# A change to a kernel

A Trainium2 kernel in raw Bass. Each change is traced through the code before it is run; then its result is given, and at the end why.

## The inputs

From the reference program:

~~~python
D_MODEL = 1024
BATCH = 1
SEQ = 256
DEPTH = 2
DEC_BATCH = 8
DEC_SEQ = 1
PAST_LEN = 2048
PAGE_SIZE = 128
N_BRANCH = 4
BRANCH_W = D_MODEL // N_BRANCH
RWKV_N = 64
RWKV_H = BRANCH_W // RWKV_N
RWKV_W_LORA = 32
RWKV_A_LORA = 32
RWKV_G_LORA = 64
RWKV_COLS = 3 * BRANCH_W + RWKV_W_LORA + RWKV_A_LORA + RWKV_G_LORA
RWKV_GN_EPS = 64e-5
ML_DH = 64
ML_H = BRANCH_W // ML_DH
ML_CONV = 4
GLA_H = 4
GLA_DV = BRANCH_W // GLA_H
GLA_DK = GLA_DV // 2
GLA_LORA = 16
GLA_TAU = 16.0
RG_BLOCKS = 4
RG_BW = BRANCH_W // RG_BLOCKS
RG_CONV = 4
RG_C = 8.0
CHUNK = 64
D_FF = 2816
N_EXPERTS = 8
TOP_K = 2
N_DENSE = (DEPTH + 1) // 2
N_MOE = DEPTH // 2
DN_ALPHA = (2 * DEPTH) ** 0.25
DN_BETA = (8 * DEPTH) ** -0.25
LN_EPS = 1e-5
IN_SIZES = (
    RWKV_COLS,
    2 * BRANCH_W,
    BRANCH_W,
    BRANCH_W,
    ML_H,
    ML_H,
    GLA_H * GLA_DK,
    GLA_H * GLA_DK,
    BRANCH_W,
    BRANCH_W,
    GLA_LORA,
    BRANCH_W,
    BRANCH_W,
    N_BRANCH * D_MODEL,
)
~~~

The reference program's inputs, by name, type and shape:

~~~text
x_prompt: float32 [1, 256, 1024]
x_sample: float32 [8, 1, 1024]
state_rwkv_shift: float32 [2, 8, 896]
state_rwkv_S: float32 [2, 8, 4, 64, 64]
state_mlstm_conv: float32 [2, 8, 3, 512]
state_mlstm_C: float32 [2, 8, 4, 64, 64]
state_mlstm_n: float32 [2, 8, 4, 64]
state_mlstm_m: float32 [2, 8, 4]
state_gla_S: float32 [2, 8, 4, 32, 64]
state_rglru_conv: float32 [2, 8, 3, 256]
state_rglru_h: float32 [2, 8, 256]
w_in: float32 [2, 1024, 7320]
b_in: float32 [2, 7320]
rwkv_mu: float32 [2, 896]
rwkv_w0: float32 [2, 256]
rwkv_w_up: float32 [2, 32, 256]
rwkv_a0: float32 [2, 256]
rwkv_a_up: float32 [2, 32, 256]
rwkv_g_up: float32 [2, 64, 256]
rwkv_k_k: float32 [2, 256]
rwkv_k_a: float32 [2, 256]
rwkv_r_k: float32 [2, 4, 64]
rwkv_ln_w: float32 [2, 256]
rwkv_ln_b: float32 [2, 256]
mlstm_conv_w: float32 [2, 4, 512]
mlstm_conv_b: float32 [2, 512]
mlstm_norm_w: float32 [2, 256]
gla_alpha_up: float32 [2, 16, 128]
gla_alpha_b: float32 [2, 128]
gla_norm_w: float32 [2, 256]
rglru_conv_w: float32 [2, 4, 256]
rglru_conv_b: float32 [2, 256]
rglru_wa: float32 [2, 4, 64, 64]
rglru_ba: float32 [2, 256]
rglru_wx: float32 [2, 4, 64, 64]
rglru_bx: float32 [2, 256]
rglru_lambda: float32 [2, 256]
w_branch: float32 [2, 4, 256, 1024]
w_out: float32 [2, 1024, 1024]
ln1_g: float32 [2, 1024]
ln1_b: float32 [2, 1024]
ffn_wg: float32 [1, 1024, 2816]
ffn_wu: float32 [1, 1024, 2816]
ffn_wd: float32 [1, 2816, 1024]
moe_router: float32 [1, 1024, 8]
moe_router_b: float32 [1, 8]
moe_wg: float32 [1, 8, 1024, 2816]
moe_wu: float32 [1, 8, 1024, 2816]
moe_wd: float32 [1, 8, 2816, 1024]
ln2_g: float32 [2, 1024]
ln2_b: float32 [2, 1024]
~~~

## The kernel

This version passes the check below. Parts that the changes do not touch are left out, as marked.

~~~python
from contextlib import ExitStack
import numpy as np
import concourse.bass as bass
from concourse import mybir
F32 = mybir.dt.float32
F32R = mybir.dt.float32r
I32 = mybir.dt.int32
U32 = mybir.dt.uint32
ALU = mybir.AluOpType
ACT = mybir.ActivationFunctionType
AX_X = mybir.AxisListType.X
P = 128
D = 1024
KT = D // P
DEPTH = 2
TP, TD = 256, 8
T = TP + TD
FF = 2816
NE = 8
CH = 64
NC = TP // CH
ALPHA = (2 * DEPTH) ** 0.25
LN_EPS = 1e-5
TR, TK, TV, TLO, TMI, TMQ, TMK, TMV, TGQ, TGK, TMO, TGV, TGG, TRX, TRY = 0, 2, 4, 6, 7, 8, 10, 12, 14, 15, 16, 18, 20, 22, 24
NU = 26
NG = 32
NM = NU + NG
# ... lines 28 to 31 left out
GR = 8
RG, ML, GL, RW = 3, 1, 2, 0
FC = FF // 256
FT = FF // P
# ... lines 36 to 49 left out
    at, = (gate for gate, name in TAILS.items() if name == tail)
# ... lines 51 to 96 left out
HI_SLOT = [0, 1, 2, 3] * 7 + [0, 1, 2] * 2 + [0, 1, 2, 3] * 8
# ... lines 98 to 102 left out
    at = 0
# ... lines 104 to 110 left out
NPAR = _cols()
# ... lines 112 to 118 stand in the diff
        at += n
    return at
NCON = _const_cols()
def constants():
# ... lines 123 to 125 left out
    def put(name, m):
        c[:m.shape[0], CC[name]:CC[name] + m.shape[1]] = m
    b64, b16 = s // 64 == t // 64, s // 16 == t // 16
    put("ident", np.eye(P))
    put("bo", b64 * 1.0)
# ... lines 131 to 136 stand in the diff
    put("mlo", -1.0 * (b64 & ~b16 & (t < s)))
    put("i64", 1.0 * (i[:, None] % 64 == np.arange(64)[None]))
    put("neg", np.where(s <= t, 0.0, -1e30))
# ... lines 140 to 142 left out
    put("reset", np.tile(1.0 * (np.arange(TP) % CH != 0), (P, 1)))
    put("ones", np.ones((P, TP)))
    put("tri", 1.0 * (s < t))
    put("iota", np.tile(np.arange(P), (P, 1)))
    return c
class Steps:
    def __init__(self, nc, ctx, engine, table):
        self.engine = engine
        self.first, self.count, self.sem, self.fired, self.seen = {}, {}, {}, {}, {}
        for name, n in table:
            g = self.group(name, n)
            if g not in self.sem:
                self.sem[g] = ctx.enter_context(nc.semaphore(f"{g}_{engine}"))
# ... lines 156 to 161 left out
    def step(self, name, i=0):
        if RECORD:
            self.seen[name] = self.seen.get(name, 0) + 1
            return self.scratch, 1
        g, first = self.first[name]
        assert self.fired[g] % self.count[g] == first + i, (self.engine, name, i, self.fired[g], self.count[g], first)
        self.fired[g] += 1
        return self.sem[g], 1
    def at(self, name, l, i=0):
        if RECORD:
            return self.scratch, 1
        g, first = self.first[name]
        return self.sem[g], l * self.count[g] + first + i + 1
RECORD = False
PE_TABLE = (
# ... lines 177 to 180 left out
    ("gt.dy", 1), ("n2.var", 1), ("rw.wa", 1), ("rw.g", 1), ("rw.ksum", 1),
    ("rw.bonus", 1), ("rd.dsa", 1), ("rd.dy", 1), ("rw.turn", 1), ("rw.bk", 2),
# ... lines 183 to 189 stand in the diff
    ("rg.sqrt", 1), ("ml.silu", 1), ("ml.exps", 1), ("ml.og", 1), ("gate.tile", 32),
    ("ml.d", 4), ("ml.abs", 1), ("n1.sq", 1), ("n1.sqrt", 1), ("gl.og", 1),
# ... lines 192 to 199 stand in the diff
    ("rg.var", 1), ("rg.out", 1), ("ml.conv", 1), ("ml.rows", 1), ("ml.qk", 1),
    ("ml.dec_rows", 1), ("ml.gcol", 1), ("mg.up", 32), ("ml.sd", 4), ("ml.kw", 4),
# ... lines 202 to 204 left out
    ("rw.mixed", 1), ("gt.kv", 1), ("gt.dec", 1), ("gt.dq", 1), ("gt.dy", 1), ("n2.centred", 1),
    ("n2.var", 1), ("gt.branch", 1), ("rw.sg", 1), ("rw.rk", 1), ("rw.ksum", 1),
    ("rw.bonus", 1), ("rw.cum", 1), ("rw.ops", 1), ("rd.dx", 1), ("rd.sa", 1), ("rd.vk", 1), ("rd.dec", 1), ("rd.dr", 1),
# ... lines 208 to 215 stand in the diff
def mid(ap, n):
    return ap.unsqueeze(1).broadcast_to([ap.shape[0], n, ap.shape[1]])
def program(nc, A, O):
    with ExitStack() as ctx:
        where, end = {}, [SBUF_FIRST]
        def sb(name, shape, dt=F32, at=None):
# ... lines 222 to 225 left out
        def sem(name):
            return ctx.enter_context(nc.semaphore(name))
        pe_of = Steps(nc, ctx, "pe", PE_TABLE)
        act_of = Steps(nc, ctx, "act", ACT_TABLE)
        dve_of = Steps(nc, ctx, "dve", DVE_TABLE)
# ... lines 231 to 233 left out
        act_link, dve_link, tail_link = sem("act_link"), sem("dve_link"), sem("tail_link")
        hi_done, lo_done, x_hi, x_lo = sem("hi_done"), sem("lo_done"), sem("x_hi"), sem("x_lo")
        const_in, router_in, x_in = sem("const_in"), sem("router_in"), sem("x_in")
        par_in, layer_in = sem("par_in"), sem("layer_in")
        ml_state_in, gl_state_in, rw_state_in = sem("ml_state_in"), sem("gl_state_in"), sem("rw_state_in")
        state_out, decoded_out = sem("state_out"), sem("decoded_out")
        slot_in = [sem(f"slot_in{i}") for i in range(XSLOTS)]
        logits_done, rows_turned, rows_hi, rows_lo = sem("logits_done"), sem("rows_turned"), sem("rows_hi"), sem("rows_lo")
        top_known, top_exp, masked, ranked = sem("top_known"), sem("top_exp"), sem("masked"), sem("ranked")
        rounds_known, rows_begun = sem("rounds_known"), sem("rows_begun")
        placed, place_ready, placeT_pe, placeT_ready = sem("placed"), sem("place_ready"), sem("placeT_pe"), sem("placeT_ready")
        rows_gathered, rows_kept = sem("rows_gathered"), sem("rows_kept")
        gathered, gather_kept, gather_split = sem("gathered"), sem("gather_kept"), sem("gather_split")
# ... lines 247 to 252 stand in the diff
        con = sb("con", [P, NCON])
        par = sb("par", [P, NPAR])
        half = sb("half", [P, NPAR])
# ... lines 256 to 258 left out
        X = sb("X", [P, KT, T])
        V8 = sb("V8", [P, KT, T])
        small = sb("small", [P, 612])
        count_i = sb("count_i", [1, 4], I32)
        SQ8 = sb("SQ8", [P, KT, T])
        BIG = sb("BIG", [P, (NU + GR + KT) * T])
# ... lines 265 to 271 left out
        WH = sb("WH", [P, AHEAD, SLOT], F32R, at=where["BIG"])
# ... lines 273 to 291 left out
        MG = BIG[:, (NU + GR) * T:(NU + GR + KT) * T].rearrange("p (n t) -> p n t", t=T)
        mA = ctx.enter_context(nc.psum_tensor("mA", [P, 4, 512], F32))
        mW = ctx.enter_context(nc.psum_tensor("mW", [P, 4, 512], F32))
# ... lines 295 to 301 stand in the diff
            return pc(name, i, lo, hi, half)
# ... lines 303 to 320 left out
        n0 = sm(2, TD)
# ... lines 322 to 327 left out
        lam4 = sm(2)
# ... lines 329 to 405 left out
        YE = ar(D)
        PGT = ar(2, T)
# ... lines 408 to 411 left out
        class Weight:
# ... lines 413 to 428 left out
            def lo(self, half):
                return lo_done, 2 * self.split + half + 1
# ... lines 431 to 442 left out
        of_pair, of_up, of_out, of_ffn = {}, {}, {}, []
        for l in range(DEPTH):
            for n, item in enumerate(PAIRS):
                if item[0] == "u":
                    source, user = A["w_in"][l, item[1] // 2], pe_of.at("u.tile", l, 2 * n + 1)
                else:
                    _, g, q = item
# ... lines 450 to 463 left out
        def halves_of(ap, half):
            return ap[:, SLOT // 2 * half:SLOT // 2 * half + SLOT // 2]
        def landed(m, j):
            k = j % XSLOTS
# ... lines 468 to 473 stand in the diff
            eng.wait_ge(rounds_known, 1)
            return eng.value_load(count_i[0:1, 0:1], min_val=NE // 2 - 1, max_val=3 * (NE // 2) - 1)
        @block.sync
        def _(sp):
            sp.dma_start(X[:, :, :], A["x"]).then_inc(x_in, 16)
            for i, w in enumerate(weights):
                if w.freed:
                    sp.wait_ge(*w.freed)
                sp.dma_start(w.raw, w.source).then_inc(slot_in[w.slot], 16)
                if i == 1:
                    sp.dma_start(con[:, :], A["const"]).then_inc(const_in, 16)
            def load_expert(m, row, j):
                sp.wait_ge(*used(m, j - XSLOTS))
                if j in (XSLOTS, PAIR):
                    sp.sem_inc(rows_begun, 1)
                sp.dma_start(expert_slot(j), A["moe"][bass.ds(row + ROW[j % PAIR], 1), :, :].rearrange("a p n -> (a p) n"))\
                    .then_inc(slot_in[j % XSLOTS], 16)
            sp.wait_ge(decoded_out, 16 * DECODED * DEPTH)
            for j in range(XSLOTS):
                load_expert(0, 0, j)
            tail = last_pair(sp)
# ... lines 495 to 497 left out
                    load_expert(m, rows[j // PAIR], j)
# ... lines 499 to 515 stand in the diff
                    pool.dma_start(dst, A[src][l]).then_inc(layer_in, 16)
# ... lines 517 to 528 left out
        numbers, emptied = {}, []
# ... lines 530 to 536 left out
        for l in range(DEPTH):
            tiles = gates = ups = 0
# ... lines 539 to 559 left out
        def pair_of(kind, l, i=0):
# ... lines 561 to 563 left out
        def acc(kind, l, i):
            return mA[:, numbers[kind, l, i] % 4, 0:T]
        def ff_acc(c, i):
            return (mW, mA)[c % 2][:, i, 0:T]
        def filler(work, table):
            def fill(point):
                for _ in range(table.get(point, 0)):
                    next(work)
                if point == "rest":
# ... lines 573 to 578 stand in the diff
                act.wait_ge(*used(m, hi_user_before(j)))
                nact.activation(WH[:, HI_SLOT[j % PAIR], :], expert_slot(j), ACT.Copy).then_inc(weights_hi, 1)
            def keep_rows(n, part):
                act.wait_ge(rows_gathered, 2 * n + (part + 1))
                nact.activation(YE[:, 512 * part:512 * part + 512], mW[:, 3 - part, :], ACT.Copy).then_inc(rows_kept, 1)
# ... lines 584 to 599 left out
            tail = last_pair(act)
# ... lines 601 to 605 left out
            def experts(m, last):
                for u in range(2):
# ... lines 608 to 643 left out
                    nact.activation(YE, WF[:, 0:1024], ACT.Copy).then_inc(down_kept, 1)
# ... lines 645 to 650 left out
        def _(act):
            nact = nc.scalar
            linked = [0]
            def link(ins):
                linked[0] += 1
                ins.then_inc(act_link, 1)
# ... lines 657 to 662 stand in the diff
            act.wait_ge(x_in, 16)
            for half in range(2):
                round_x(half)
            for l in range(DEPTH):
                act.wait_ge(par_in, 16 * (l + 1))
                if l:
                    act.wait_ge(state_out, 16 * STORES * l)
                    act.wait_ge(decoded_out, 16 * DECODED * l)
                act.wait_ge(*dve_of.at("u.half", l))
                def squares(name, tiles):
                    act.wait_ge(*dve_of.at(f"{name}.centred", l))
                    nact.activation(OT[:, tiles, :], OO[:, tiles, :], ACT.Square).then_inc(*act_of.step(f"{name}.sq"))
# ... lines 675 to 679 left out
                def tail(gate):
# ... lines 681 to 699 left out
                def streamed():
                    u = gate = split = 0
                    for n, item in enumerate(PAIRS):
# ... lines 703 to 711 left out
                        for q in range(2):
# ... lines 713 to 717 left out
                            else:
# ... lines 719 to 721 left out
                                nact.activation(GT[:, gate % GR, :], acc("gate", l, gate), ACT.Tanh, scale=0.5,
                                                bias=hc("bgate", KT * item[1] + 2 * item[2] + q))\
# ... lines 724 to 844 left out
                store(O["rS"][l], SS[:, :, NC, :])
# ... lines 846 to 869 stand in the diff
                    w = of_ffn[i]
# ... lines 871 to 873 left out
                    nact.activation(w.rounded, w.raw, ACT.Copy).then_inc(hi_done, 2)
                if l == 0:
                    act.wait_ge(*dve_of.at("rw.branch", l))
# ... lines 877 to 895 left out
        def moe_vector(dve, v, link, linked):
            MUL, ADD, SUB, MAX, EQ = ALU.mult, ALU.add, ALU.subtract, ALU.max, ALU.is_equal
# ... lines 898 to 965 left out
            tail = last_pair(dve)
# ... lines 967 to 969 left out
                    ins = v.tensor_scalar(PL[:, i, :], C("iota"), RANK[:, i, bass.ds(n, 1)], None, EQ)
# ... lines 971 to 975 left out
# ... lines 976 to 984 stand in the diff
                                XEH[:, u, 4 * part:4 * part + 4, :].bitcast(F32), SUB).then_inc(gather_split, 1)
# ... lines 986 to 994 left out
            dve.sem_inc(scatter_added, 1)
# ... lines 996 to 1035 left out
            with dve.Fori(0, tail) as m:
                experts(m, False)
# ... lines 1038 to 1044 stand in the diff
            v = nc.vector
            linked = [0, 0]
            def link(ins):
                linked[0] += 1
                links[0] += 1
                own = linked[0]
                ins.then_inc(dve_link, 1)
                between[0](f"link{links[0]}")
                dve.wait_ge(dve_link, own)
            def done(ins, name, i=0):
                ins.then_inc(*dve_of.step(name, i))
                dve.wait_ge(*dve_of.at(name, layer[0], i))
            layer, links, between = [0], [0], [None]
            MUL, ADD, SUB, MAX = ALU.mult, ALU.add, ALU.subtract, ALU.max
# ... lines 1059 to 1188 left out
            def streamed():
                l, up, n, behind = layer[0], 0, 0, []
                for item in STREAM:
# ... lines 1192 to 1210 left out
                    _, g, q2 = item
# ... lines 1212 to 1228 left out
            def head_norm(fill, name, tiles, eps):
                l = layer[0]
                fill(f"{name}.mean")
                dve.wait_ge(*pe_of.at(f"{name}.mean", l))
                done(v.tensor_tensor(OO[:, tiles, :], OO[:, tiles, :], mW[:, 0:2, 0:T], SUB), f"{name}.centred")
                fill(f"{name}.var")
                dve.wait_ge(*pe_of.at(f"{name}.var", l))
                done(v.tensor_scalar(OT[:, tiles, :], mW[:, 2:4, 0:T], eps, None, ADD), f"{name}.var")
                fill(f"{name}.sqrt")
                dve.wait_ge(*act_of.at(f"{name}.sqrt", l))
                link(v.reciprocal(OT[:, tiles, :], OT[:, tiles, :]))
# ... lines 1240 to 1246 stand in the diff
                fill = filler(streamed(), DVE_FILL)
                links[0], between[0] = 0, fill
# ... lines 1249 to 1260 stand in the diff
                dve.wait_ge(*act_of.at("u.tile", l, 1))
# ... lines 1262 to 1314 left out
                v.tensor_tensor_scan(row(0), C("ones", TP, 4), f[:, 0:TP], 0.0, MUL, ADD)
# ... lines 1316 to 1488 left out
                    v.tensor_tensor(QT, NB[:, :, 0:P], mid(C("ident"), 4), ADD)
# ... lines 1490 to 1528 left out
                done(v.tensor_tensor(rr, OO[:, 0:2, :], GG, MUL), "rw.branch")
                fill("rest")
                def split_ffn(i):
# ... lines 1532 to 1560 stand in the diff
                        for q in range(2):
                            ins = v.scalar_tensor_tensor(FTH[:, c % 2, q, :], FTH[:, c % 2, q, :], 1.0,
                                                         ff_acc(c, q), ADD, MUL)
                        link(ins)
                        dve.wait_ge(*pe_of.at("ff.part", l, 2 * c + 1))
# ... lines 1566 to 1568 left out
                        tiles = slice(2 * c, 2 * c + 2)
                        link(v.tensor_copy(HH[:, tiles, :], HF[:, c % 2, :, :]))
                        v.tensor_tensor(HL[:, tiles, :], HF[:, c % 2, :, :], HH[:, tiles, :].bitcast(F32), SUB)\
                            .then_inc(*dve_of.step("ff.hl", c))
                        split_ffn(2 * c + 3)
                    split_ffn(2 * FC + 2)
                    for p in range(4):
# ... lines 1576 to 1595 stand in the diff
                n = P if i < 2 else TD
# ... lines 1597 to 1603 left out
            ones = C("ones", P)
# ... lines 1605 to 1613 left out
            tail = last_pair(pe)
# ... lines 1615 to 1618 left out
                    ins = nc.tensor.transpose(mW[:, 2, P * i:P * i + m], PG[0:m, i, :], C("ident", m, m))
# ... lines 1620 to 1633 left out
                    ins = nc.tensor.transpose(mW[:, 3 - part, P * k:P * k + P], YE[:, f:f + P], C("ident"))
                ins.then_inc(gathered, 1)
            def scatter(n, i, placed):
                pe.wait_ge(scatter_added, n * 4 + (i // 2 + 1))
                for q in range(2):
                    mm(mW[:, 2 + q, 0:T], YE[:, P * (i + q):P * (i + q) + P], placed).then_inc(scattered, 1)
# ... lines 1640 to 1646 left out
            def experts(m, last):
                for u in range(2):
# ... lines 1649 to 1654 left out
                            ins = nc.tensor.transpose(mA[:, 2 + b, P * q:P * q + P], HT[:, b, P * q:P * q + P], C("ident"))
                        ins.then_inc(hidden_turned, 1)
                    def down(c):
# ... lines 1658 to 1662 left out
                        wh, wl = WH[:, HI_SLOT[j], :], expert_low(j)
# ... lines 1664 to 1669 left out
                    def gate_up(c, part):
# ... lines 1671 to 1674 left out
                        wh, wl = WH[:, HI_SLOT[j], :], expert_low(j)
# ... lines 1676 to 1704 left out
            with pe.Fori(tail, tail + 1) as m:
# ... lines 1706 to 1716 stand in the diff
                return nc.tensor.matmul(out, w, x, start=start, stop=stop, skip_group_check=True)
            def turn(out, x, n=P):
                return nc.tensor.transpose(out, x, C("ident", n, n))
            def free(n):
                if n >= 4:
                    pe.wait_ge(*emptied[n - 4])
# ... lines 1723 to 1730 stand in the diff
                    yield
            def split_tile(kind, l, i, w, q, name):
                free(numbers[kind, l, i])
                wh, wl = (x.rearrange("p (k n) -> p k n", k=KT)[:, :, P * q:P * q + P] for x in (w.rounded, w.low))
                for k in range(KT):
                    if q == 0 and k % 4 == 0:
                        pe.wait_ge(*w.lo(k // 4))
# ... lines 1738 to 1742 left out
            def plain_pair(kind, name, l, i0, w, x):
                pe.wait_ge(*w.landed)
# ... lines 1745 to 1762 stand in the diff
                        return mA[:, numbers[name, l, k] % 4, :]
# ... lines 1764 to 1819 left out
                def streamed():
                    n = up = 0
                    for item in STREAM:
                        if item[0] in ("u", "gate"):
                            w = of_pair[l, n]
                            kind, i0 = ("u", 2 * n) if item[0] == "u" else ("gate", 2 * n - NU)
                            if n < PLAIN:
# ... lines 1827 to 1833 stand in the diff
                            continue
                        if item[0] == "tail":
                            yield from tail_of(item[1])
                            continue
                        _, g, q2 = item
                        w = of_up[l, g]
                        if q2 == 0:
                            pe.wait_ge(*w.landed)
                            pe.wait_ge(*dve_of.at({RG: "rg.out", ML: "mt.branch", GL: "gt.branch", RW: "rw.branch"}[g], l))
# ... lines 1843 to 2101 left out
                head_norm("n0", (0, 1))
# ... lines 2103 to 2131 stand in the diff
                            i = 2 * c + part
                            pe.wait_ge(*of_ffn[i].lo(1))
# ... lines 2134 to 2141 stand in the diff
                            ins.then_inc(*pe_of.step("ff.part", i))
                    pe.wait_ge(*dve_of.at("ff.hid", l, FC - 2))
                    for p in range(4):
                        for w in range(3):
                            i = 2 * FC + 3 * p + w
                            pe.wait_ge(*of_ffn[i].lo(1))
                            tiles = range(KT * w, min(KT * w + KT, FT))
                            pe.wait_ge(*dve_of.at("ff.hl", l, tiles[-1] // 2))
                            wh, wl = (x.rearrange("p (k n) -> p k n", k=KT) for x in (of_ffn[i].rounded, of_ffn[i].low))
                            for q in range(2):
                                if w == 0:
                                    free(numbers["d", l, 2 * p + q])
                                for k in tiles:
                                    for a, x in ((wh, HH), (wh, HL), (wl, HH)):
                                        ins = mm(acc("d", l, 2 * p + q), a[:, k % KT, P * q:P * q + P], x[:, k, :],
                                                 k == 0 and a is wh and x is HH, k == FT - 1 and a is wl)
                                if w == 2:
# ... lines 2159 to 2172 stand in the diff
    off = np.concatenate([[0], np.cumsum(IN_SIZES)])
    rw, mqk, mv, mo, mi, mf, gq, gk, gv, gg, ga, rx, ry, gates = off[:14]
# ... lines 2175 to 2194 left out
def lay_out(i):
    f = {k: np.asarray(x) for k, x in i.items()}
    L = DEPTH
# ... lines 2198 to 2205 left out
    bias = np.zeros((L, NM * P), np.float32)
# ... lines 2207 to 2211 left out
    down = np.zeros((3 * KT * P, D), np.float32)
# ... lines 2213 to 2254 left out
OUTS = {"y": (P, KT, T), "h": (DEPTH, P, 2, 9), "rconv": (DEPTH, P, 2, 3, 9), "shift": (DEPTH, P, 7, 9), "m": (DEPTH, 4, 9),
# ... lines 2256 to 2275 left out
    return tuple(np.ascontiguousarray(a) for a in out)
# ... lines 2277 to 2282 left out
    O = {k: nc.dram_tensor(f"out_{k}_dram", shape, F32, kind="ExternalOutput").ap() for k, shape in OUTS.items()}
# ... lines 2284 to 2286 left out
~~~

## The check

Each version is built for the chip and then run in the instruction-level simulator with its race detector on. The run must end, and the outputs must be finite and agree with the reference within bounds. A version can fail by a data race, a semaphore race, a deadlock, NaN or inf, wrong values, a read of memory that it has not written, or a refusal by the build. The simulator fills memory that was never written with NaN and refuses most reads of bytes that still belong to an earlier tile. The race detector takes semaphore waits and drains, with what follows from them, as order. Queue order serves between TensorE's matmuls and transposes, except in the row-tile case below; on another engine it does not order a compute instruction's write after an earlier compute instruction's read, whatever the distance. It also counts as data races, when nothing orders them, two engines on one PSUM bank and 32-partition quadrant, reads included; two matmuls from different row tiles of one tiling mode into one bank and quadrant; and two Pool instructions in which different Q7 cores both read or both write the same 16 partitions, the cores being counted from each operand's start partition. A wait on an engine's compute instruction covers its earlier compute instructions. Most reads of SBUF or PSUM bytes last written under another tensor's name are refused, padding included.

## Change 1, to the kernel above

~~~diff
--- before.py
+++ after.py
@@ -112,7 +112,7 @@
 CC = {}
 def _const_cols():
     at = 0
-    for name, n in (("ident", P), ("mean", 1), ("ones", TP), ("tri", P), ("iota", P), ("eps", 1),
+    for name, n in (("ident", P), ("mean", 1), ("mean4", 1), ("ones", TP), ("tri", P), ("iota", P), ("eps", 1),
                     ("bo", P), ("bom", P), ("mb", 256), ("mk", 256), ("ml16", P), ("mlo", P),
                     ("i64", 64), ("neg", P), ("gv", 256), ("gy", 256), ("gm", 256), ("reset", TP)):
         CC[name] = at
@@ -131,6 +131,7 @@
     put("bom", b64 / 64.0)
     put("eps", np.full((P, 1), 4 * LN_EPS))
     put("mean", np.full((P, 1), 1.0 / D))
+    put("mean4", np.full((P, 1), 2.0 / D))
     put("mb", np.concatenate([-1.0 * (b16 & (s < t)), -1.0 * (b64 & (s <= t))], 1))
     put("mk", np.concatenate([1.0 * (b64 & (s < t)), 1.0 * (b64 & (s <= t))], 1))
     put("ml16", -1.0 * (b16 & (t < s)))
@@ -183,7 +184,7 @@
     ("rw.l", 2), ("rw.p2", 2), ("rw.p4", 2), ("rw.p8", 2), ("rw.q", 2),
     ("rw.et", 2), ("rw.e", 6), ("rw.wt", 2), ("rw.z", 4), ("rw.s", 4),
     ("rw.y", 2), ("n0.mean", 1), ("n0.var", 1), ("mg.out", 8), ("ln.mean", 2),
-    ("ln.var", 2), ("ff.part", 30), ("ff.down", 8),
+    ("ln.delta", 2), ("ln.var", 2), ("ff.part", 30), ("ff.down", 8),
 )
 ACT_TABLE = (
     ("u.tile", 26), ("rg.tanh", 1), ("lg.exp", 1), ("rg.exp", 1), ("rg.gelu", 1),
@@ -192,8 +193,8 @@
     ("gl.exp", 1), ("n2.sq", 1), ("n2.sqrt", 1), ("rw.lora", 1), ("rw.ksq", 1),
     ("rw.wa", 1), ("rw.g", 1), ("rw.ksqrt", 1), ("rw.exp", 1), ("rw.p2", 2),
     ("rw.p4", 2), ("rw.p8", 2), ("rw.et", 2), ("rw.wt", 2), ("n0.sq", 1),
-    ("n0.sqrt", 1), ("ln.sq", 4), ("ln.sqrt", 2), ("ln.half", 2),
-    ("ln.norm", 2), ("ff.tanh", 11),
+    ("n0.sqrt", 1), ("ln.sq", 8), ("ln.dsq", 2), ("ln.sqrt", 2), ("ln.x", 6),
+    ("ff.tanh", 11),
 )
 DVE_TABLE = (
     ("u.half", 1), ("lg.in", 1), ("rg.conv", 1), ("rg.loga", 1), ("rg.gelu_in", 1),
@@ -208,8 +209,8 @@
     ("rd.dy", 1), ("rd.dout", 1), ("rw.turned", 1), ("rw.bk", 2), ("rw.l", 2),
     ("rw.q0", 2), ("rw.q1", 2), ("rw.q2", 2), ("rw.v0", 2), ("rw.e", 6),
     ("rw.z", 4), ("rw.state", 4), ("rw.y", 2), ("n0.centred", 1), ("n0.var", 1),
-    ("rw.branch", 1), ("ms.sum", 4), ("mg.out", 8), ("ln.centred", 4),
-    ("ln.scaled", 4), ("ff.hid", 11), ("ff.hl", 11), ("ff.down", 8),
+    ("rw.branch", 1), ("ms.sum", 4), ("mg.out", 8), ("ln.sum", 2), ("ln.shifted", 2), ("ln.centred", 2),
+    ("ln.squares", 2), ("ln.var", 2), ("ln.scaled", 8), ("ln.x", 2), ("ff.hid", 11), ("ff.hl", 11), ("ff.down", 8),
 )
 def col(ap, n):
     return ap.unsqueeze(2).broadcast_to([ap.shape[0], ap.shape[1], n])
@@ -247,6 +248,7 @@
         weights_used, weights_hi, weights_lo = sem("weights_used"), sem("weights_hi"), sem("weights_lo")
         tanh_done, gated, hidden = sem("tanh_done"), sem("gated"), sem("hidden")
         hidden_turned, turned_hi, turned_lo = sem("hidden_turned"), sem("turned_hi"), sem("turned_lo")
+        last_centred = sem("last_centred")
         down_kept, scattered, scatter_added = sem("down_kept"), sem("scattered"), sem("scatter_added")
         XH, XL = sb("XH", [P, KT, T], F32R), sb("XL", [P, KT, T], F32R)
         slots = sb("slots", [P, SLOTS, SLOT])
@@ -295,7 +297,7 @@
         WF = mW[:, :, :].rearrange("p a b -> p (a b)")
         def C(name, n=P, rows=P):
             return con[0:rows, CC[name]:CC[name] + n]
-        mean_of = C("mean", 1).broadcast_to([P, P])
+        mean_of, mean_of_half = (C(name, 1).broadcast_to([P, P]) for name in ("mean", "mean4"))
         def pc(name, i=0, lo=0, hi=P, src=par):
             return src[lo:hi, PC[name] + i:PC[name] + i + 1]
         def hc(name, i=0, lo=0, hi=P):
@@ -468,6 +470,10 @@
             return slot_in[k], (m * (PAIR // XSLOTS) + (uses0[k] + j // XSLOTS + 1)) * 16
         def used(m, j):
             return weights_used, m * PAIR + (j + 1 + XSLOTS)
+        def x_ready(l, i, p):
+            return act_of.at("ln.x", l, 3 * i + p) if p < 3 else dve_of.at("ln.x", l, i)
+        def shift_bank(l, i):
+            return mA[:, numbers["out", 0, 4] % 4, 0:T] if l == i == 0 else mW[:, 0, 0:T]
         block = ctx.enter_context(nc.Block())
         STORES, DECODED = 7, 5
         def last_pair(eng):
@@ -499,17 +505,17 @@
             with sp.Fori(tail, tail + 1) as m:
                 for j in range(XSLOTS, PAIR):
                     load_expert(m, (NE // 2 - 1) * PAIR, j)
-            sp.wait_ge(*act_of.at("ln.half", 1, 1))
-            sp.dma_start(O["y"][:, 0:4, :], X[:, 0:4, :]).then_inc(state_out, 16)
-            sp.wait_ge(*act_of.at("ln.norm", 1, 1))
-            sp.dma_start(O["y"][:, 4:8, :], X[:, 4:8, :]).then_inc(state_out, 16)
-            sp.wait_ge(state_out, 16 * (STORES * DEPTH + 2))
+            for p in range(4):
+                sp.wait_ge(*x_ready(1, 1, p))
+                sp.dma_start(O["y"][:, 2 * p:2 * p + 2, :], X[:, 2 * p:2 * p + 2, :]).then_inc(state_out, 16)
+            sp.wait_ge(state_out, 16 * (STORES * DEPTH + 4))
             sp.wait_ge(decoded_out, 16 * DECODED * DEPTH)
         @block.gpsimd
         def _(pool):
             for l in range(DEPTH):
                 if l:
-                    pool.wait_ge(*act_of.at("ln.norm", l - 1, 1))
+                    for p in (2, 3):
+                        pool.wait_ge(*x_ready(l - 1, 1, p))
                 pool.dma_start(par[:, :], A["par"][l]).then_inc(par_in, 16)
                 for dst, src in ((lora[:, :], "lora"), (alup[:, :], "alup"), (rgw[:, :, :], "rgw"), (shift_in, "shift"),
                                  (mbuf, "mconv"), (rbuf, "rconv"), (h0, "h0"), (n0, "n0"), (m0, "m0")):
@@ -573,6 +579,7 @@
                     for _ in work:
                         pass
             return fill
+        LAST_BANKS = mW[:, 2:4, 0:T], mA[:, 0:2, 0:T], mA[:, 2:4, 0:T], mW[:, 2:4, 0:T]
         def moe_scalar(act, nact):
             def round_weights(m, j):
                 act.wait_ge(*landed(m, j))
@@ -657,6 +664,8 @@
                 act.wait_ge(act_link, linked[0])
             def store(dst, src):
                 act.dma_start(dst, src).then_inc(state_out, 16)
+            SQUARES = (slice(0, 4), slice(4, 6), slice(6, 7), slice(7, 8))
+            LAST_SQUARES = tuple(slice(2 * p, 2 * p + 2) for p in range(4))
             def round_x(half):
                 tiles = slice(4 * half, 4 * half + 4)
                 nact.activation(XH[:, tiles, :], X[:, tiles, :], ACT.Copy).then_inc(x_hi, 1)
@@ -846,24 +855,38 @@
                 head_norm("n0", slice(0, 2))
                 fill("rest")
                 def norm(i):
-                    for h in range(2):
-                        act.wait_ge(*dve_of.at("ln.centred", l, 2 * i + h))
-                        nact.activation(V8[:, 4 * h:4 * h + 4, :], SQ8[:, 4 * h:4 * h + 4, :], ACT.Square)\
-                            .then_inc(*act_of.step("ln.sq", 2 * i + h))
-                    act.wait_ge(*pe_of.at("ln.var", l, i))
-                    nact.activation(V8[:, 1, :], mW[:, 1, 0:T], ACT.Sqrt, bias=C("eps", 1)).then_inc(*act_of.step("ln.sqrt", i))
-                    for j in range(KT):
-                        if j % 4 == 0:
-                            act.wait_ge(*dve_of.at("ln.scaled", l, 2 * i + j // 4))
-                        ins = nact.activation(X[:, j, :], SQ8[:, j, :], ACT.Identity, scale=pc(f"ln{i + 1}g", j),
-                                              bias=pc(f"ln{i + 1}b", j))
-                        if j % 4 == 3:
-                            ins.then_inc(*act_of.step(("ln.half", "ln.norm")[j // 4], i))
-                            if l == i == 0:
-                                act.wait_ge(*act_of.at(("ln.half", "ln.norm")[j // 4], l, i))
-                                round_x(j // 4)
+                    if l and i:
+                        nact.activation(lam4[:, 0:1], C("eps", 1), ACT.Sqrt)
+                    for n, tiles in enumerate(LAST_SQUARES if l and i else SQUARES):
+                        if l and i:
+                            act.wait_ge(last_centred, n + 1)
+                        elif n == 0:
+                            act.wait_ge(*dve_of.at("ln.centred", l, i))
+                        else:
+                            act.wait_ge(*dve_of.at(("mg.out", "ff.down")[i], l, n + 4))
+                        nact.activation(V8[:, tiles, :], SQ8[:, tiles, :], ACT.Square).then_inc(*act_of.step("ln.sq", 4 * i + n))
+                    if l and i:
+                        act.wait_ge(*pe_of.at("ln.var", l, i))
+                        nact.activation(V8[:, 3, :], mW[:, 1, 0:T], ACT.Sqrt, bias=C("eps", 1)).then_inc(*act_of.step("ln.sqrt", i))
+                    else:
+                        act.wait_ge(*pe_of.at("ln.delta", l, i))
+                        nact.activation(V8[:, 2, :], shift_bank(l, i), ACT.Square).then_inc(*act_of.step("ln.dsq", i))
+                        act.wait_ge(*dve_of.at("ln.var", l, i))
+                        nact.activation(V8[:, 3, :], V8[:, 3, :], ACT.Sqrt, bias=C("eps", 1)).then_inc(*act_of.step("ln.sqrt", i))
+                    for p in range(4 if l == i == 0 else 3):
+                        act.wait_ge(*dve_of.at("ln.scaled", l, 4 * i + p))
+                        for j in (2 * p, 2 * p + 1):
+                            ins = nact.activation((XH if l == i == 0 else X)[:, j, :], SQ8[:, j, :], ACT.Identity,
+                                                  scale=pc(f"ln{i + 1}g", j), bias=pc(f"ln{i + 1}b", j))
+                            if l == i == 0 and j % 2 == 0:
+                                ins.then_inc(x_hi, 1)
+                        if p < 3:
+                            ins.then_inc(*act_of.step("ln.x", 3 * i + p))
+                        else:
+                            ins.then_inc(x_hi, 1)
                     if l == 0 and i == 1:
-                        act.wait_ge(*act_of.at("ln.norm", l, i))
+                        for p in range(4):
+                            act.wait_ge(*x_ready(l, i, p))
                         for half in range(2):
                             round_x(half)
                 def round_ffn(i):
@@ -976,9 +999,9 @@
             def turned(n, u):
                 dve.wait_ge(placeT_pe, n + 1)
                 v.tensor_copy(PGT[:, u, :], mW[:, 2, 0:T]).then_inc(placeT_ready, 1)
-            def add(n, i):
+            def add(n, i, bank=mW[:, 2:4, 0:T]):
                 dve.wait_ge(scattered, n * KT + (i + 2))
-                v.tensor_tensor(SQ8[:, i:i + 2, :], SQ8[:, i:i + 2, :], mW[:, 2:4, 0:T], ADD).then_inc(scatter_added, 1)
+                v.tensor_tensor(SQ8[:, i:i + 2, :], SQ8[:, i:i + 2, :], bank, ADD).then_inc(scatter_added, 1)
             def split_tokens(n, u, part):
                 dve.wait_ge(gather_kept, 2 * n + (part + 1))
                 v.tensor_tensor(XEL[:, u, 4 * part:4 * part + 4, :], mW[:, 3 - part, :].rearrange("p (k n) -> p k n", k=4),
@@ -1038,7 +1061,10 @@
             with dve.Fori(tail, tail + 1) as m:
                 experts(m, True)
             for i in range(0, KT, 2):
-                add(tail * 2 + 2, i)
+                add(tail * 2 + 2, i, LAST_BANKS[i // 2])
+                if i == 2:
+                    dve.wait_ge(scatter_added, tail * 8 + 11)
+                    v.tensor_tensor(V8[:, 0:2, :], SQ8[:, 0:2, :], SQ8[:, 2:4, :], ADD).then_inc(*dve_of.step("ln.sum", 1))
             dve.wait_ge(scatter_added, tail * 8 + 13)
         @block.vector
         def _(dve):
@@ -1240,7 +1266,7 @@
                 link(v.tensor_tensor(OO[:, tiles, :], OO[:, tiles, :], OT[:, tiles, :], MUL))
             def split_x(n, h):
                 tiles = slice(4 * h, 4 * h + 4)
-                dve.wait_ge(x_hi, 2 * n + h + 1)
+                dve.wait_ge(x_hi, 3 * n + h + 1)
                 v.tensor_tensor(XL[:, tiles, :], X[:, tiles, :], XH[:, tiles, :].bitcast(F32), SUB).then_inc(x_lo, 1)
             for l in range(DEPTH):
                 layer[0] = l
@@ -1249,12 +1275,12 @@
                 dve.wait_ge(par_in, 16 * (l + 1))
                 done(v.tensor_scalar(half[:, :], par[:, :], 0.5, None, MUL), "u.half")
                 for h in range(2):
-                    split_x(2 * l, h)
+                    split_x(l, h)
                 fill("loads9")
                 dve.wait_ge(*loads(l, 9))
                 dve.wait_ge(const_in, 16)
                 if l:
-                    dve.wait_ge(*act_of.at("ln.norm", l - 1, 1))
+                    dve.wait_ge(*act_of.at("ln.x", l - 1, 5))
                 link(v.memset(LG[:, T:2 * T], 0.0))
                 v.tensor_copy(LG[:, 2 * T:2 * T + 2], par[:, PC["lam"]:PC["lam"] + 2])
                 fill("u.tile1")
@@ -1532,29 +1558,89 @@
                     w = of_ffn[i]
                     dve.wait_ge(*w.hi(1))
                     v.tensor_tensor(w.low, w.raw, w.rounded.bitcast(F32), SUB).then_inc(lo_done, 2)
+                def finish(n, i, kind, name):
+                    halves = [slice(0, 4), slice(4, 8)]
+                    if i == 4:
+                        dve.wait_ge(*pe_of.at("ln.mean", l, n))
+                        v.tensor_tensor(SQ8[:, halves[0], :], SQ8[:, halves[0], :], mid(mW[:, 0, 0:T], 4), SUB)\
+                            .then_inc(*dve_of.step("ln.centred", n))
+                        done(v.scalar_tensor_tensor(SQ8[:, halves[1], :], X[:, halves[1], :], 2 * ALPHA, mid(mW[:, 0, 0:T], 4),
+                                                    MUL, SUB), "ln.shifted", n)
+                    dve.wait_ge(*pe_of.at(name, l, i))
+                    if i < 4:
+                        done(v.scalar_tensor_tensor(SQ8[:, i, :], X[:, i, :], 2 * ALPHA, acc(kind, l, i), MUL, ADD), name, i)
+                    else:
+                        done(v.tensor_tensor(SQ8[:, i, :], SQ8[:, i, :], acc(kind, l, i), ADD), name, i)
+                    if i in (1, 2):
+                        link(v.tensor_tensor(V8[:, 0, :], V8[:, 0, :] if i == 2 else SQ8[:, 0, :], SQ8[:, i, :], ADD))
+                    if i == 3:
+                        v.tensor_tensor(V8[:, 0, :], V8[:, 0, :], SQ8[:, i, :], ADD).then_inc(*dve_of.step("ln.sum", n))
+                    if i == 4:
+                        dve.wait_ge(*act_of.at("ln.sq", l, 4 * n))
+                        link(v.tensor_tensor(V8[:, 0:2, :], V8[:, 0:2, :], V8[:, 2:4, :], ADD))
+                        link(v.tensor_tensor(V8[:, 0, :], V8[:, 0, :], V8[:, 1, :], ADD))
+                    if i == 5:
+                        link(v.tensor_tensor(V8[:, 1, :], SQ8[:, 4, :], SQ8[:, 5, :], ADD))
+                        dve.wait_ge(*act_of.at("ln.sq", l, 4 * n + 1))
+                        link(v.tensor_tensor(V8[:, 4, :], V8[:, 4, :], V8[:, 5, :], ADD))
+                        link(v.tensor_tensor(V8[:, 0, :], V8[:, 0, :], V8[:, 4, :], ADD))
+                    if i == 6:
+                        v.tensor_tensor(V8[:, 1, :], V8[:, 1, :], SQ8[:, 6, :], ADD)
+                        dve.wait_ge(*act_of.at("ln.sq", l, 4 * n + 2))
+                        v.tensor_tensor(V8[:, 0, :], V8[:, 0, :], V8[:, 6, :], ADD).then_inc(*dve_of.step("ln.squares", n))
                 for i in range(KT):
-                    dve.wait_ge(*pe_of.at("mg.out", l, i))
-                    done(v.scalar_tensor_tensor(SQ8[:, i, :], X[:, i, :], 2 * ALPHA, acc("out", l, i), MUL, ADD), "mg.out", i)
+                    finish(0, i, "out", "mg.out")
                     if l == 0 and i in (1, 3):
                         split_ffn(i // 2)
                 def norm(i):
-                    halves = [slice(0, 4), slice(4, 8)]
-                    dve.wait_ge(*pe_of.at("ln.mean", l, i))
-                    for h in range(2):
-                        v.tensor_tensor(SQ8[:, halves[h], :], SQ8[:, halves[h], :], mid(mW[:, 0, 0:T], 4), SUB)\
-                            .then_inc(*dve_of.step("ln.centred", 2 * i + h))
-                    dve.wait_ge(*dve_of.at("ln.centred", l, 2 * i + 1))
+                    pairs = [slice(2 * p, 2 * p + 2) for p in range(4)]
+                    def centre(p):
+                        return v.tensor_tensor(SQ8[:, pairs[p], :], SQ8[:, pairs[p], :], mid(shift_bank(l, i), 2), SUB)
+                    def scale(p):
+                        v.tensor_tensor(SQ8[:, pairs[p], :], SQ8[:, pairs[p], :], mid(V8[:, 3, :], 2), MUL)\
+                            .then_inc(*dve_of.step("ln.scaled", 4 * i + p))
+                    def shape(p):
+                        for j in (2 * p, 2 * p + 1):
+                            ins = v.tensor_scalar(X[:, j, :], SQ8[:, j, :], pc(f"ln{i + 1}g", j), pc(f"ln{i + 1}b", j), MUL, ADD)
+                        return ins
+                    if l and i:
+                        dve.wait_ge(*pe_of.at("ln.mean", l, i))
+                        for p in range(4):
+                            centre(p).then_inc(last_centred, 1)
+                        dve.wait_ge(last_centred, 4)
+                    else:
+                        dve.wait_ge(*pe_of.at("ln.delta", l, i))
+                        dve.wait_ge(*act_of.at("ln.dsq", l, i))
+                        dve.wait_ge(*pe_of.at("ln.var", l, i))
+                        v.tensor_tensor(V8[:, 3, :], mW[:, 1, 0:T], V8[:, 2, :], SUB).then_inc(*dve_of.step("ln.var", i))
+                        centre(0)
+                        link(centre(1))
                     dve.wait_ge(*act_of.at("ln.sqrt", l, i))
-                    link(v.reciprocal(V8[:, 1, :], V8[:, 1, :]))
-                    for h in range(2):
-                        v.tensor_tensor(SQ8[:, halves[h], :], SQ8[:, halves[h], :], mid(V8[:, 1, :], 4), MUL)\
-                            .then_inc(*dve_of.step("ln.scaled", 2 * i + h))
-                    if l or i:
-                        dve.wait_ge(*act_of.at("ln.norm", l, i))
+                    link(v.reciprocal(V8[:, 3, :], V8[:, 3, :]))
+                    scale(0)
+                    scale(1)
+                    if l == i == 0:
+                        dve.wait_ge(*dve_of.at("ln.scaled", l, 1))
+                        for p in range(4):
+                            if p < 2:
+                                link(centre(2 + p))
+                            shape(p) if p < 3 else done(shape(p), "ln.x", i)
+                            dve.wait_ge(*(act_of.at("ln.x", l, p) if p < 3 else (x_hi, 3)))
+                            v.tensor_tensor(XL[:, pairs[p], :], X[:, pairs[p], :], XH[:, pairs[p], :].bitcast(F32), SUB)\
+                                .then_inc(x_lo, 1)
+                            if p < 2:
+                                scale(2 + p)
+                                dve.wait_ge(*dve_of.at("ln.scaled", l, 2 + p))
+                        return
+                    for p in (2, 3):
+                        if not (l and i):
+                            link(centre(p))
+                        scale(p)
+                    dve.wait_ge(*dve_of.at("ln.scaled", l, 4 * i + 3))
+                    done(shape(3), "ln.x", i)
+                    dve.wait_ge(*act_of.at("ln.x", l, 3 * i + 2))
                 norm(0)
                 if l == 0:
-                    for h in range(2):
-                        split_x(1, h)
                     for c in range(FC):
                         split_ffn(2 * c + 2)
                         dve.wait_ge(*act_of.at("ff.tanh", l, c))
@@ -1576,20 +1662,20 @@
                         if p < 3:
                             split_ffn(2 * FC + 3 * p + 3)
                         for i in range(2 * p, 2 * p + 2):
-                            dve.wait_ge(*pe_of.at("ff.down", l, i))
-                            done(v.scalar_tensor_tensor(SQ8[:, i, :], X[:, i, :], 2 * ALPHA, acc("d", l, i), MUL, ADD),
-                                 "ff.down", i)
+                            finish(1, i, "d", "ff.down")
                         if p < 3:
                             split_ffn(2 * FC + 3 * p + 4)
                             split_ffn(2 * FC + 3 * p + 5)
                 else:
                     moe_vector(dve, v, link, linked)
                 norm(1)
-        def moe_tensor(pe, mm, mean):
+        def moe_tensor(pe, mm):
             pe.wait_ge(router_in, 32)
             for i in range(3):
                 n = P if i < 2 else TD
                 for k in range(KT):
+                    if i == 0 and k % 2 == 0:
+                        pe.wait_ge(*x_ready(1, 0, k // 2))
                     ins = mm(mA[0:n, 0, NE * i:NE * i + NE], X[:, k, P * i:P * i + n], router[:, k, :], k == 0, k == KT - 1)
             ins.then_inc(logits_done, 1)
             def turn_rows_of_x(i):
@@ -1706,11 +1792,18 @@
                 experts(m, True)
             pe.wait_ge(down_kept, tail * 2 + 3)
             for i in range(0, KT, 2):
-                scatter(tail * 2 + 2, i, PGT[:, 1, :])
-                if i:
-                    mean(1, i - 2)
-            pe.wait_ge(scatter_added, tail * 8 + 13)
-            mean(1, KT - 2)
+                if i in (0, 6):
+                    pe.wait_ge(scatter_added, tail * 8 + (9 if i == 0 else 10))
+                for q in range(2):
+                    mm(LAST_BANKS[i // 2][:, q, :], YE[:, P * (i + q):P * (i + q) + P], PGT[:, 1, :]).then_inc(scattered, 1)
+            pe.wait_ge(*dve_of.at("ln.sum", 1, 1))
+            for k in (0, 1):
+                mm(mW[:, 0, 0:T], mean_of, V8[:, k, :], k == 0, False)
+            for k in range(4, KT):
+                if k % 2 == 0:
+                    pe.wait_ge(scatter_added, tail * 8 + (12 if k == 4 else 13))
+                ins = mm(mW[:, 0, 0:T], mean_of, SQ8[:, k, :], False, k == KT - 1)
+            ins.then_inc(*pe_of.step("ln.mean", 1))
         @block.tensor
         def _(pe):
             def mm(out, w, x, start=True, stop=True):
@@ -1723,8 +1816,8 @@
             def tile(kind, l, i, w, x, name):
                 free(numbers[kind, l, i])
                 for k, (wk, xk) in enumerate(zip(w, x)):
-                    if k == 4 and rest_of_x:
-                        pe.wait_ge(*rest_of_x.pop())
+                    if k % 2 == 0 and x_pairs:
+                        pe.wait_ge(*x_pairs.pop(0))
                     ins = mm(acc(kind, l, i), wk, xk, k == 0, k == len(w) - 1)
                     if k == len(w) - 1:
                         ins.then_inc(*pe_of.step(name, i))
@@ -1745,18 +1838,16 @@
                 wt = w.raw.rearrange("p (k n) -> p k n", k=KT)
                 for q in range(2):
                     yield from tile(kind, l, i0 + q, [wt[:, k, P * q:P * q + P] for k in range(KT)], x, name)
-            rest_of_x = []
+            x_pairs = []
             bo = C("bo")
             pe.wait_ge(x_in, 16)
             for l in range(DEPTH):
                 xs = [X[:, k, :] for k in range(KT)]
                 if l:
-                    pe.wait_ge(*act_of.at("ln.half", l - 1, 1))
-                def mean(i, k0):
-                    for k in (k0, k0 + 1):
-                        ins = mm(mW[:, 0, 0:T], mean_of, SQ8[:, k, :], k == 0, k == KT - 1)
-                    if k == KT - 1:
-                        ins.then_inc(*pe_of.step("ln.mean", i))
+                    x_pairs[:] = [x_ready(l - 1, 1, p) for p in range(4)]
+                def mean_of_first(n):
+                    pe.wait_ge(*dve_of.at("ln.sum", l, n))
+                    mm(mW[:, 0, 0:T], mean_of_half, V8[:, 0, :]).then_inc(*pe_of.step("ln.mean", n))
                 def tail_of(name):
                     def into(k):
                         free(numbers[name, l, k])
@@ -1827,7 +1918,7 @@
                                 yield from plain_pair(kind, f"{kind}.tile", l, i0, w, xs)
                             else:
                                 if n == PLAIN:
-                                    pe.wait_ge(x_lo, 4 * l + 2)
+                                    pe.wait_ge(x_lo, 6 * l + 2)
                                 for q in range(2):
                                     yield from split_tile(kind, l, i0 + q, w, q, f"{kind}.tile")
                             n += 1
@@ -2103,29 +2194,45 @@
                 fill("rest")
                 pe.wait_ge(*dve_of.at("ms.sum", l, 3))
                 for p in range(4):
-                    for _ in plain_pair("out", "mg.out", l, 2 * p, of_out[l, p], [MG[:, k, :] for k in range(KT)]):
-                        pass
-                    if p:
-                        pe.wait_ge(*dve_of.at("mg.out", l, 2 * p - 1))
-                        mean(0, 2 * p - 2)
+                    for n, _ in enumerate(plain_pair("out", "mg.out", l, 2 * p, of_out[l, p], [MG[:, k, :] for k in range(KT)])):
+                        if p == 2 and n == KT - 1:
+                            mean_of_first(0)
                 def norm(i):
-                    for k in range(KT):
-                        if k % 4 == 0:
-                            pe.wait_ge(*act_of.at("ln.sq", l, 2 * i + k // 4))
-                        ins = mm(mW[:, 1, 0:T], mean_of, V8[:, k, :], k == 0, k == KT - 1)
-                    ins.then_inc(*pe_of.step("ln.var", i))
-                    pe.wait_ge(*act_of.at("ln.half", l, i))
-                    rest_of_x.append(act_of.at("ln.norm", l, i))
+                    if l and i:
+                        for p in range(4):
+                            pe.wait_ge(*act_of.at("ln.sq", l, 4 * i + p))
+                            for k in (2 * p, 2 * p + 1):
+                                ins = mm(mW[:, 1, 0:T], mean_of, V8[:, k, :], k == 0, k == KT - 1)
+                                if k == 0:
+                                    ins.then_inc(*pe_of.step("ln.delta", i))
+                        ins.then_inc(*pe_of.step("ln.var", i))
+                        return
+                    pe.wait_ge(*dve_of.at("ln.squares", l, i))
+                    mm(shift_bank(l, i), mean_of, V8[:, 1, :], True, False)
+                    pe.wait_ge(*dve_of.at(("mg.out", "ff.down")[i], l, KT - 1))
+                    mm(shift_bank(l, i), mean_of, SQ8[:, 7, :], False, True).then_inc(*pe_of.step("ln.delta", i))
+                    mm(mW[:, 1, 0:T], mean_of, V8[:, 0, :], True, False)
+                    pe.wait_ge(*act_of.at("ln.sq", l, 4 * i + 3))
+                    mm(mW[:, 1, 0:T], mean_of, V8[:, 7, :], False, True).then_inc(*pe_of.step("ln.var", i))
                 if l == DEPTH - 1:
                     pe.wait_ge(*pe_of.at("mg.out", l, KT - 1))
                     pe.sem_inc(weights_used, XSLOTS)
-                pe.wait_ge(*dve_of.at("mg.out", l, KT - 1))
-                mean(0, KT - 2)
                 norm(0)
                 if l == 0:
-                    rest_of_x[:] = [(x_lo, 4)]
-                    pe.wait_ge(x_lo, 3)
-                    for c in range(FC):
+                    for p in range(4):
+                        pe.wait_ge(x_lo, p + 3)
+                        for part in range(2):
+                            pe.wait_ge(*of_ffn[part].lo(1))
+                            wh, wl = (w.rearrange("p (k n) -> p k n", k=KT) for w in (of_ffn[part].rounded, of_ffn[part].low))
+                            for q in range(2):
+                                for k in (2 * p, 2 * p + 1):
+                                    for w, x in ((wh, XH), (wh, XL), (wl, XH)):
+                                        ins = mm(ff_acc(0, 2 * part + q), w[:, k, P * q:P * q + P], x[:, k, :],
+                                                 k == 0 and w is wh and x is XH, k == KT - 1 and w is wl)
+                            if p == 3:
+                                ins.then_inc(*pe_of.step("ff.part", part))
+                    pe.wait_ge(*dve_of.at("ln.x", l, 0))
+                    for c in range(1, FC):
                         if c >= 2:
                             pe.wait_ge(*dve_of.at("ff.hid", l, c - 2))
                         for part in range(2):
@@ -2134,8 +2241,6 @@
                             wh, wl = (w.rearrange("p (k n) -> p k n", k=KT) for w in (of_ffn[i].rounded, of_ffn[i].low))
                             for q in range(2):
                                 for k in range(KT):
-                                    if k == 4 and rest_of_x:
-                                        pe.wait_ge(*rest_of_x.pop())
                                     for w, x in ((wh, XH), (wh, XL), (wl, XH)):
                                         ins = mm(ff_acc(c, 2 * part + q), w[:, k, P * q:P * q + P], x[:, k, :],
                                                  k == 0 and w is wh and x is XH, k == KT - 1 and w is wl)
@@ -2159,14 +2264,10 @@
                                     ins.then_inc(*pe_of.step("ff.down", 2 * p + q))
                             if w < 2:
                                 ins.then_inc(*pe_of.step("ff.part", i - p))
-                        if p:
-                            pe.wait_ge(*dve_of.at("ff.down", l, 2 * p - 1))
-                            mean(1, 2 * p - 2)
-                    pe.wait_ge(*dve_of.at("ff.down", l, KT - 1))
-                    mean(1, KT - 2)
+                            if (p, w) == (2, 0):
+                                mean_of_first(1)
                 else:
-                    pe.wait_ge(*rest_of_x.pop())
-                    moe_tensor(pe, mm, mean)
+                    moe_tensor(pe, mm)
                 norm(1)
 IN_SIZES = (896, 512, 256, 256, 4, 4, 128, 128, 256, 256, 16, 256, 256, 4096)
 def projection_columns():
~~~

### Trace

1. The diff, hunk by hunk.
- Constants: `mean4` is one new column holding 2.0/D. `con` grows by 4 bytes per partition.
- Tables: PE gains `ln.delta`. ACT gets `ln.sq` 8, `ln.dsq` 2 and `ln.x` 6, and loses `ln.half` and `ln.norm`. DVE gains `ln.sum`, `ln.shifted`, `ln.squares`, `ln.var` and `ln.x`; `ln.scaled` becomes 8 and `ln.centred` 2.
- Semaphore `last_centred`; helpers `mean_of_half`, `x_ready` and `shift_bank` (an mA bank for l = i = 0, otherwise mW bank 0).
- SP stores y in four pairs. Pool waits for pairs 2 and 3 of X.
- ACT `norm`: squares by pieces, `ln.dsq` into V8[2], sqrt in V8[3]. It writes XH directly at l = i = 0, with increments of `x_hi`.
- DVE: `finish`, the new `norm`, and `split_x` waiting on `3 * n + h + 1`. The last MoE adds go through `LAST_BANKS`.
- PE: `x_pairs`, `mean_of_first`, `norm`, the first feed-forward block by pairs of X, waits on `x_lo`, and the last scatter.

2. Arithmetic of the shifted mean. V8[0] = SQ8[0]+...+SQ8[3], and the weight 2/1024 gives the mean of the first 512 features. After `ln.centred` those four tiles sum to zero, so `ln.delta` needs only tiles 4 to 7. V8[1] holds 4+5+6, and SQ8[7] is added by the second matmul. The squares are V8[0] (tiles 0 to 6) plus V8[7]. Variance is then mean square minus delta squared, from `mW[:, 1, 0:T], V8[:, 2, :], SUB`. That instruction has one PSUM input, which is legal. The arithmetic closes.

3. Does `mean_of_first(0)` ever run, and without a cycle? `tile` yields once per k, so n = 7 at p = 2 is the end of tile 4. It waits for `ln.sum`, which DVE fires at i = 3, after mg.out 3. DVE at i = 4 then waits for `ln.mean` and afterwards for mg.out 4, which PE has already issued. There is no cycle.

4. Are V8 pieces overwritten while still read? ACT squares 0:4 after `ln.centred`, which follows `ln.mean`, so PE has finished reading V8[0]. V8[2] and V8[3] are folded in at i = 4 under `link`, before `ln.dsq` and `ln.var` rewrite them. V8[1] is rewritten at i = 5, after the linked add of i = 4. PE reads V8[0] and V8[1] after `ln.squares`. Other uses of V8 stand in lines left out.

5. PSUM banks at l = i = 0. `ff_acc(0, i)` takes all four mW banks, while the delta lies in the bank of out 4, in mA. That bank was emptied by mg.out 4 before `ln.squares`. ACT reads it for `ln.dsq`, and DVE waits for `ln.dsq` before `centre`. PE enters mW only after `x_lo` reaches 3, past DVE's read of mW[1]. It enters mA (c = 1) only after DVE `ln.x`, past `centre(3)`. Elsewhere but in the last norm `ln.delta` restarts mW bank 0 after `ln.squares`, which follows `ln.shifted`. No bank conflict here.

6. Step counts. In the last norm `ln.dsq`, DVE's `ln.var`, `ln.squares` and `ln.centred` are not fired. Would an assertion trip? Before the change `ln.sq` fired 0 and 1 and then `ln.sqrt` fired 0, which one shared group in table order would have refused. That makes one group per name for such entries likely, though `group` is left out. With separate groups, each value waited for is reached: `ln.dsq` at l = 1, i = 0 is 3, and three fire.

7. `x_lo`: two from `split_x` in layer 0, four from norm(0), two in layer 1, total 8. PE waits for `6 * l + 2` = 2 and 8, and for `p + 3` = 3, 4, 5, 6. These agree.

8. `x_hi`: the first `round_x` calls give 2. In ACT's norm at l = i = 0 the loop has `if l == i == 0 and j % 2 == 0: ins.then_inc(x_hi, 1)`. By hand:
- p = 0: j = 0 gives 3; j = 1 increments `ln.x` only.
- p = 1: j = 2 gives 4.
- p = 2: j = 4 gives 5.
- p = 3: j = 6 gives 6; j = 7 takes `else: ins.then_inc(x_hi, 1)` and gives 7.

DVE for p = 3 waits on `(x_hi, 3)`. That value fits a count of two plus one single increment after j = 7. Here it is reached when XH[0] has been written, long before XH[6] and XH[7].

9. Does something else order the pair-3 read? DVE then runs `v.tensor_tensor(XL[:, pairs[p], :], X[:, pairs[p], :], XH[:, pairs[p], :].bitcast(F32), SUB)` with p = 3, reading XH[6:8]. Its latest ACT wait is `act_of.at("ln.x", l, 2)`, the end of j = 5. `ln.scaled` 3 runs from DVE to ACT, so it permits the ACT writes but does not hold the read. `done(shape(3), "ln.x", i)` is DVE's own. ACT's writes of XH[6] and XH[7] are therefore unordered with DVE's read. PE's wait for `x_lo` 6 follows only that DVE read, so its matmuls on XH[6:8] are unordered with ACT as well.

10. The same surplus later. In layer 1, `split_x(1, h)` waits for 4 and 5, both already passed by the count of 7. ACT's `round_x` after norm(1) of layer 0 brings it to 8 and 9. DVE's read of XH in `split_x` then lacks its order against that `round_x`, a second race of the same kind. All increments of `x_hi` come from ACT, in order, so the fault is in the data and not in the semaphore.

11. Last MoE part. `scatter_added` runs 9, 10, 11, 12, 13 above tail*8. `ln.sum` waits for 11, PE for 12 and 13, and the reuse of mW[2:4] at i = 6 for 10. `last_centred` reaches 4. These counts close on the printed lines.

12. Weighing. No hang and no build refusal follows from the printed lines. The certain fault is the early `x_hi` wait: on every schedule nothing orders ACT's write of XH[6:8] with the DVE and PE reads in layer 0. XH holds finite older data, so wrong values could follow too, but the detector meets the unordered access first. The forecast is a data race in SBUF on XH.

Verdict before the run: it fails with a data race (chance of passing: 3 in 100).

### Result

The version failed with a data race.

~~~text
RaceCondition: Single-core race (core 0)
READ(X_58) without proper synchronization with prior op WRITE(X_58) which is DVE instruction #416, but this READ is only synchronized with DVE instructions through #415.
Prior Instruction I-4463 : DVE TensorScalarPtr wait:S[dve_link]>=62 out=[dt.float32@X_58_set:[[2112, 128], [1, 264]]] in=[dt.float32@SQ8_62_set:[[2112, 128], [1, 264]], dt.float32@par_53_set+120:[[152, 128], [1, 1]], dt.float32@par_53_set+128:[[152, 128], [1, 1]]] op0=AluOpType.mult reverse0=False op1=AluOpType.add reverse1=False apply_transpose=False is_tensor_scalar_addr=False is_scalar_tensor_tensor=False is_tensor_tensor_scan=False negate_second_output=False 
Current Instruction I-4466 : DVE TensorTensor wait:S[ln.x_act]>=1 out=[dt.float32r@XL_50_set:[[2112, 128], [1, 528]]] in=[dt.float32@X_58_set:[[2112, 128], [1, 528]], dt.float32@XH_49_set:[[2112, 128], [1, 528]]] op=AluOpType.subtract  update:S[x_lo]++1
~~~

## Trying a fix

Both quoted instructions are DVE's. I-4463 is `shape(0)` at j = 0, writing X[0], DVE #416. Its `dve_link` wait, 62, is for `link(centre(2))`, #415. I-4466 is the p = 0 XL subtraction, reading X[0:2]. Its wait, `ln.x` 1, is ACT's count for XH, permitted by `ln.scaled`, so it says nothing of `shape(0)`. The change left `shape(p)` without a semaphore for p < 3, so p = 1 and 2 fail likewise; only p = 3 has `done`. A DVE completion wait after each shape is needed, and `link` supplies it. Steps 8 to 10 name another fault: surplus `x_hi` increments. Without them j = 7 makes the count 3, and the later `round_x` calls make 4 and 5, matching both waits.

~~~diff
--- before.py
+++ after.py
@@ -879,6 +879,4 @@
                             ins = nact.activation((XH if l == i == 0 else X)[:, j, :], SQ8[:, j, :], ACT.Identity,
                                                   scale=pc(f"ln{i + 1}g", j), bias=pc(f"ln{i + 1}b", j))
-                            if l == i == 0 and j % 2 == 0:
-                                ins.then_inc(x_hi, 1)
                         if p < 3:
                             ins.then_inc(*act_of.step("ln.x", 3 * i + p))
@@ -1625,5 +1623,5 @@
                             if p < 2:
                                 link(centre(2 + p))
-                            shape(p) if p < 3 else done(shape(p), "ln.x", i)
+                            link(shape(p)) if p < 3 else done(shape(p), "ln.x", i)
                             dve.wait_ge(*(act_of.at("ln.x", l, p) if p < 3 else (x_hi, 3)))
                             v.tensor_tensor(XL[:, pairs[p], :], X[:, pairs[p], :], XH[:, pairs[p], :].bitcast(F32), SUB)\
~~~

Each XL subtraction now follows its shape by a DVE wait, which covers both tiles. `x_hi` 3 arrives only after XH[7], and layer 1 waits for the two new roundings. The three added links run after `fill("rest")`, so earlier fill points keep their numbers; a table entry for a later link is unlikely. No memory is added. The main risk is a fault hidden behind these two, in V8 or the last MoE banks, where lines are left out. Chance of passing: 85 in 100.

The patched version passed the check.

The pass confirms the two hunks together; neither ran alone, and the patched version was not run on a chip. `link(shape(p))` cures the reported race by ordering DVE's write before its read. Dropping the `x_hi` increments mends the fault of steps 8 to 10, which no run reported. Given up is DVE's freedom to start the XL subtraction before `shape(p)` completes. The forecast's word on later link entries guesses at the left-out `DVE_FILL`. The printed lines show no further place to mend.

## Why change 1 failed

The rule that decides the case is in the check's terms and in the Trainium skill's VectorE page: DVE order does not make a read after a write safe without a semaphore. Before the change ACT wrote all of X in `norm`, and `split_x` read it behind an `x_hi` wait, so the wait on ACT covered both operands.

That page also measured that one intervening DVE op removes the staleness, and X[1]'s write lies between the reported pair. X[1] itself is written directly before the read, which starts at X[0], so harm on a chip is not settled.

The trace in hindsight. The outcome was reached by another cause than the reported one. Steps 8 and 9 decided the forecast, with `x_hi` passing 3 at XH[0]. Their count of 3, 4, 5, 6, 7 recounts correctly. That fault is real in the code but no run reported it: the message stops at p = 0, and the patched version drops those extra increments together with the reported fault.

Step 9 quoted the very subtraction but tested only its XH operand. Step 12 is false in "The forecast is a data race in SBUF on XH", as a statement of the race that the run would report: the reported pair is X[0] written and read by DVE. Step 6 rested on the left-out `group`; the assertion in `step` acts while the program is built, and the version was built and then run up to the race, so no step count tripped it in any layer.

To carry over. When a change makes VectorE write a buffer and read it back a few lines later, check every operand of the reader for a semaphore wait or a drain that covers its own writer; a wait on another engine's step serves only if that step is itself ordered after the write.
